# A change to a kernel

A Trainium2 kernel in Tile. Each change is traced through the code before it is run; then its result is given, and at the end why.

## The inputs

From the reference program:

~~~python
D_MODEL = 1024
BATCH = 1
SEQ = 512
DEPTH = 2
N_META = 16
EXPAND = 2
D_INNER = EXPAND * D_MODEL
GLA_HEADS = 4
GLA_DK = D_INNER // 2
GLA_DV = D_INNER
GLA_HK = GLA_DK // GLA_HEADS
GLA_HV = GLA_DV // GLA_HEADS
GLA_RANK = 16
GLA_TAU = 16.0
GLA_CHUNK = 64
GLA_PROJ = 2 * GLA_DK + GLA_DV + D_INNER + GLA_RANK
DIFF_HEAD_DIM = 128
DIFF_HEADS = D_INNER // (2 * DIFF_HEAD_DIM)
DIFF_PROJ = 4 * D_INNER
DIFF_QBLOCK = 128
REL_BUCKETS = 32
REL_MAX_EXACT = 16
REL_MAX_DIST = 128
EPS = 1e-6
N_GLA = (DEPTH + 1) // 2
N_DIFF = DEPTH // 2
kernel_name = "hybrid_gla_diffattn_meta_trunk"
_drawn_inputs = setup_inputs
def setup_inputs(seed: int = 0) -> dict:
    key = jax.random.key(seed)
    ks = jax.random.split(key, 16)
    nrm = jax.random.normal
    f32 = jnp.float32
    return {
        "x": nrm(ks[0], (BATCH, SEQ, D_MODEL), f32),
        "meta": nrm(ks[1], (N_META, D_MODEL), f32),
        "g_norm": 1.0 + 0.02 * nrm(ks[2], (DEPTH, D_MODEL), f32),
        "gla_w_in": nrm(ks[3], (N_GLA, D_MODEL, GLA_PROJ), f32) * D_MODEL ** -0.5,
        "gla_w_gate_up": nrm(ks[4], (N_GLA, GLA_RANK, GLA_DK), f32) * GLA_RANK ** -0.5,
        "gla_b_gate": 0.1 * nrm(ks[5], (N_GLA, GLA_DK), f32),
        "gla_gnorm": 1.0 + 0.02 * nrm(ks[6], (N_GLA, D_INNER), f32),
        "gla_w_out": nrm(ks[7], (N_GLA, D_INNER, D_MODEL), f32) * D_INNER ** -0.5,
        "diff_w_in": nrm(ks[8], (N_DIFF, D_MODEL, DIFF_PROJ), f32) * D_MODEL ** -0.5,
        "diff_lam": 0.1 * nrm(ks[9], (N_DIFF, 4, DIFF_HEAD_DIM), f32),
        "diff_gnorm": 1.0 + 0.02 * nrm(ks[10], (N_DIFF, 2 * DIFF_HEAD_DIM), f32),
        "diff_w_out": nrm(ks[11], (N_DIFF, D_INNER, D_MODEL), f32) * D_INNER ** -0.5,
        "rel_bias": 0.5 * nrm(ks[12], (REL_BUCKETS, DIFF_HEADS), f32),
        "g_final": 1.0 + 0.02 * nrm(ks[13], (D_MODEL,), f32),
    }
def setup_inputs(seed=0):
    import zlib
    import numpy as np
    out = dict(_drawn_inputs(seed))
    spreads = {}
    factors = {'gla_gnorm': 4.768, 'diff_gnorm': 8.0, 'g_final': 2.746}
    for name, (base, spread) in spreads.items():
        noise = np.random.default_rng([zlib.crc32(name.encode()), seed]).standard_normal(out[name].shape)
        drawn = base * np.exp(spread * noise) if base else spread * noise
        out[name] = __import__('jax').numpy.asarray(drawn.astype(out[name].dtype))
    for name, factor in factors.items():
        out[name] = (out[name] * factor).astype(out[name].dtype)
    return out
~~~

## The kernel

This version passes the check below. Parts that the changes do not touch are left out, as marked.

~~~python
import math
from collections import deque
from contextlib import ExitStack
import numpy as np
import concourse.bass as bass
import concourse.tile as tile
from concourse import mybir
from concourse._compat import with_exitstack
F32 = mybir.dt.float32
F32R = mybir.dt.float32r
I32 = mybir.dt.int32
AF = mybir.ActivationFunctionType
ALU = mybir.AluOpType
AX = mybir.AxisListType
PSUM = bass.MemoryType.PSUM
P = 128
D = 1024
NM = 16
M3 = 96
NR = 512
L = NM + NR
DI = 2048
KT = D // P
HT = L // 2
G_HEADS, G_HK, G_HV = 4, 256, 512
D_HEADS = 8
RANK = 16
EPS = 1e-6
LAM_INIT = 0.8 - 0.6 * math.exp(-0.3)
NEG = -1.0e30
DECAY_LIMIT = -60.0
NBUCK = 32
TLEN = 656
MASKS = ("diag", 1, 2, 4, 8, 16, 32, 64)
def shape_constants():
    ident = np.eye(P, dtype=np.float32)
    j, i = np.arange(P)[:, None], np.arange(P)[None, :]
    tri = (j <= i).astype(np.float32)
    levels = [ident]
    for s in MASKS[1:]:
        same = (j // (2 * s)) == (i // (2 * s))
# ... lines 42 to 48 left out
    for t in range(TLEN):
# ... lines 50 to 54 left out
        else:
            large = 16 + int(math.log(n / 16.0) / math.log(8.0) * 16 + 1e-9)
            hot[min(large, NBUCK - 1), t] = 1.0
    return {"ident": ident, "tri": tri, "levels": np.stack(levels), "hot": hot, "short": short}
class Weaver:
    def __init__(self):
        self.queue, self.late, self.left = deque(), [], 0.0
    def add(self, gen, us=0.0):
        self.queue.append(gen)
        self.left += us
        return gen
    def defer(self, us, fn):
        self.late.append([us, fn])
    def spent(self, us):
        for d in self.late:
            d[0] -= us
        while self.late and self.late[0][0] <= 0:
            self.late.pop(0)[1]()
    def fill(self, us):
        while us > 0 and self.queue:
            try:
                c = next(self.queue[0])
            except StopIteration:
                self.queue.popleft()
                continue
            us -= c
            self.left -= c
            self.spent(c)
    def finish(self, gen=None):
        while self.queue and (gen is None or gen in self.queue):
            self.fill(0.1)
    def settle(self):
        while self.late:
            if self.queue:
                self.fill(0.1)
            else:
                self.late.pop(0)[1]()
class Weights:
    def __init__(self, load, split):
        self.load, self.split = load, split
        self.todo, self.raws, self.ready = deque(), deque(), deque()
    def want(self, key, subs):
        for i, sub in enumerate(subs):
            self.todo.append((key if i == 0 else None, sub))
    def preload(self):
        self.raws.append(self.load(*self.todo[0][0]))
    def ahead(self):
        if self.todo:
            key, sub = self.todo.popleft()
            if key is not None:
                self.raw = self.raws.popleft() if self.raws else self.load(*key)
                nxt = next((k for k, _ in self.todo if k is not None), None)
                if nxt is not None:
                    self.raws.append(self.load(*nxt))
            self.ready.append(self.split(self.raw, *sub))
    def take(self):
        if not self.ready:
            self.ahead()
        w = self.ready.popleft()
        if not self.ready:
            self.ahead()
        return w
@with_exitstack
def trunk(ctx, tc, x, meta, g_norm, gla_w_in, gla_w_gate_up, gla_b_gate, gla_gnorm, gla_w_out,
          diff_w_in, diff_lam, diff_gnorm, diff_w_out, rel_bias, g_final,
          c_ident, c_tri, c_levels, c_hot, c_short, out):
    nc = tc.nc
    act, dve, pe, pool, sp = nc.scalar, nc.vector, nc.tensor, nc.gpsimd, nc.sync
    ctx.enter_context(tc.manual_schedule(engines={mybir.EngineType.PE}))
    x = x[0]
    g_w_in, g_w_up, g_b, g_gn, g_w_out = (
        gla_w_in[0], gla_w_gate_up[0], gla_b_gate, gla_gnorm[0], gla_w_out[0])
    d_w_in, d_lam, d_gn, d_w_out = diff_w_in[0], diff_lam[0], diff_gnorm[0], diff_w_out[0]
    cp = ctx.enter_context(tc.tile_pool(name="cp", bufs=1))
    wp = ctx.enter_context(tc.tile_pool(name="wp", bufs=2))
    dp = ctx.enter_context(tc.tile_pool(name="dp", bufs=2, space=bass.MemoryType.DRAM))
    pp_pool = ctx.enter_context(tc.tile_pool(name="pp", bufs=2, space=PSUM))
    ps_pool = ctx.enter_context(tc.tile_pool(name="ps", bufs=4, space=PSUM))
    xp = ctx.enter_context(tc.tile_pool(name="xp", bufs=1))
    kp = ctx.enter_context(tc.tile_pool(name="kp", bufs=1))
    uid = [0]
    def T(p, shape, dt, tag, **kw):
        uid[0] += 1
        return p.tile(shape, dt, tag=tag, name=f"{tag}_{uid[0]}", **kw)
    def pp_tile():
        return T(pp_pool, [P, 2, 512], F32, "pp")
    def ps_tile():
        return T(ps_pool, [P, 512], F32, "ps")
    def h2(t):
        return t.rearrange("p (a b) -> p a b", a=2)
    def split(hi, lo, src, scale=None):
        if scale is None:
            act.activation(hi, src, AF.Copy)
            dve.tensor_tensor(lo, src, hi.bitcast(F32), op=ALU.subtract)
        else:
            act.activation(hi, src, AF.Copy, scale=scale)
            dve.scalar_tensor_tensor(lo, src, scale, hi.bitcast(F32), op0=ALU.mult, op1=ALU.subtract)
    def load_w(w, r0, nk, c0):
        ncol = 2048 // nk
        t = T(wp, [P, nk, ncol], F32, "raw")
        sp.dma_start(t, w[r0:r0 + nk * P, c0:c0 + ncol].rearrange("(k p) c -> p k c", p=P))
        return t
    def split_w(raw, ca, into=None):
        nk, ncol = raw.shape[1], raw.shape[2] // 2
        wh, wl = into() if into else [T(wp, [P, nk, ncol], F32R, tag) for tag in ("wh", "wl")]
        for ks in (slice(0, nk // 2), slice(nk // 2, nk)):
            split(wh[:, ks, :], wl[:, ks, :], raw[:, ks, ca:ca + ncol])
        return wh, wl
    W = Weaver()
    ws = Weights(load_w, split_w)
    def mm3(ps, a, b, first=True, last=True):
        pairs = ((a[0], b[0]), (a[0], b[1]), (a[1], b[0]))
        for n, (l, r) in enumerate(pairs):
            pe.matmul(ps, l, r, start=first and n == 0, stop=last and n == 2)
    def split3(dst, src, lo, scale=None):
        kw = {} if scale is None else {"scale": scale}
        hi = dst[:32].bitcast(F32)
        act.activation(dst[:32], src, AF.Copy, **kw)
        act.activation(dst[96 - lo:128 - lo], src, AF.Copy, **kw)
        if scale is None:
            dve.tensor_tensor(dst[lo:lo + 32], src, hi, op=ALU.subtract)
        else:
            dve.scalar_tensor_tensor(dst[lo:lo + 32], src, scale, hi, op0=ALU.mult, op1=ALU.subtract)
    def project(w, xs, n0, nn, banks, ks=range(KT)):
        (wh, wl), (xh, xl) = w, xs
        nk = wh.shape[1]
        for k in ks:
            for n, (a, b) in enumerate(((wh, xh), (wh, xl), (wl, xh))):
                for i, bank in enumerate(banks):
                    pe.matmul(bank, a[:, k, :], b[:, k, n0 + i * nn:n0 + (i + 1) * nn],
                              start=k == 0 and n == 0, stop=k == nk - 1 and n == 2)
            yield 3 * len(banks) * max(nn / 2400.0, 0.107)
    def run(gen):
        for _ in gen:
            pass
    def rstd_of(dst, ss, n, np_=P):
        dve.tensor_scalar(dst, ss, 1.0 / n, EPS, op0=ALU.mult, op1=ALU.add)
        pool.tensor_tensor(dst, dst, mhalf[:np_, :dst.shape[1]], op=ALU.pow)
    BLK = [(0, NM)] + [(NM + P * b, P) for b in range(4)]
    class Head:
        pass
    xh = T(xp, [P, KT, L], F32R, "xh")
    xl = T(xp, [P, KT, L], F32R, "xl")
    xs = (xh, xl)
    b_all = T(kp, [P, KT, L], F32, "keep")
    gctx = ctx.enter_context(ExitStack())
    hp = gctx.enter_context(tc.tile_pool(name="hp", bufs=1))
    hT = T(hp, [P, KT, L], F32, "hT")
    gp = gctx.enter_context(tc.tile_pool(name="gp", bufs=1))
    tp = gctx.enter_context(tc.tile_pool(name="tp", bufs=5))
    def tmp():
        return T(tp, [P, L], F32, "t")
    ones = cp.tile([P, P], F32, name="ones")
    dve.memset(ones, 1.0)
    one1 = ones[:, 0:1]
    mhalf = cp.tile([P, 8], F32, name="mhalf")
    dve.memset(mhalf, -0.5)
    warm = ps_tile()
    for _ in range(12):
        pe.matmul(warm[:, :P], ones, ones, start=True, stop=True)
    ident = cp.tile([P, P], F32, name="ident")
    sp.dma_start(ident, c_ident)
    xt = []
    rows34 = cp.tile([34, P], F32, name="rows34")
    for b, tag in enumerate(("S", "qs", "ks", "qsh", "qsl")):
        t0, n = BLK[b]
        t = T(gp, [P, D], F32, tag)
        sp.dma_start(t[:n], meta if b == 0 else x[(b - 1) * P:b * P])
        xt.append(t)
        if b == 1:
            sp.dma_start(rows34[:16], g_norm.rearrange("l (k p) -> (l k) p", p=P))
            sp.dma_start(rows34[16:32], g_gn.rearrange("(k p) -> k p", p=P))
            sp.dma_start(rows34[32:34], d_gn.rearrange("(k p) -> k p", p=P))
    glr_raw = T(gp, [P, KT, RANK], F32, "a0")
    sp.dma_start(glr_raw, g_w_in[:, 6144:6160].rearrange("(k p) c -> p k c", p=P))
    def want_cols(w, cols):
        for c in cols:
            ws.want((w, 0, KT, c), [(0,), (P,)])
    want_cols(g_w_in, [2048, 2048 + 256])
    ws.preload()
    wup = T(gp, [P, D], F32, "S1")
    dve.memset(wup, 0.0)
    for r in (0, 32, 64):
        sp.dma_start(wup[r:r + RANK], g_w_up)
    for r in (16, 80):
        sp.dma_start(wup[r:r + 1], g_b)
    tri = cp.tile([P, P], F32, name="tri")
    sp.dma_start(tri, c_tri)
    short = cp.tile([32, NM + 2], F32, name="short")
    sp.dma_start(short, c_short)
    act.preload_act_table_set("natural_log_exp_and_others")
    glr = [T(gp, [P, KT, 96], F32R, tag) for tag in ("kd", "kdt0")]
    for t in glr:
        dve.memset(t.bitcast(F32), 0.0)
    gs = T(gp, [P, L], F32R, "a1")
    dve.memset(gs.bitcast(F32), 1.0)
    yt = [T(gp, [P, 4, L], F32, f"y{i}") for i in range(2)]
    xm0 = T(gp, [P, D], F32, "S0")
    sums0 = T(gp, [P, 10], F32, "sums0")
    raws = {}
    def squares(b):
        sq = T(gp, [P, D], F32, "z")
        n = BLK[b][1]
        act.activation(sq[:n], xt[b][:n], AF.Square, accum_out=sums0[:n, b:b + 1])
    def factor(b):
        n = BLK[b][1]
        rstd_of(sums0[:n, 5 + b:6 + b], sums0[:n, b:b + 1], D, n)
    def scaled(b):
        n = BLK[b][1]
        for i in range(2):
            o = yt[i][:, b - 1, :512] if b else xm0[:NM, i * 512:(i + 1) * 512]
            dve.tensor_scalar(o, xt[b][:n, i * 512:(i + 1) * 512], sums0[:n, 5 + b:6 + b], None, op0=ALU.mult)
    def raw_turn(b):
        n = BLK[b][1]
        raws[b] = [ps_tile().rearrange("p (k c) -> p k c", k=4) for _ in range(2)]
        for i, pt in enumerate(raws[b]):
            for k in range(4):
                pe.transpose(pt[:, k, :n], xt[b][:n, (4 * i + k) * P:(4 * i + k + 1) * P], ident[:n, :n])
    def raw_copy(b, i, eng):
        t0, n = BLK[b]
        o, pt = hT[:, 4 * i:4 * i + 4, t0:t0 + n], raws[b][i][:, :, :n]
        if eng is act:
            act.activation(o, pt, AF.Copy)
        else:
            dve.tensor_copy(o, pt)
    def turned(b, ks):
        for k in ks:
            pe.transpose(pts[k][:, (b - 1) * P:b * P], yt[k // 4][:, b - 1, k % 4 * P:(k % 4 + 1) * P], ident)
    with tc.manual_schedule(engines={mybir.EngineType.Activation, mybir.EngineType.DVE}):
        squares(0)
        factor(0)
        scaled(0)
        raw_turn(1)
        squares(1)
        pm = ps_tile()
        pe.transpose(pm[:, KT * NM:KT * NM + 34], rows34, ident[:34, :34])
        gains = cp.tile([P, 34], F32, name="gains")
        dve.tensor_copy(gains, pm[:, KT * NM:KT * NM + 34])
        g_sb = gains[:, :16].rearrange("p (l k) -> p l k", l=2)
        gn_sb, dg_sb = gains[:, 16:32], gains[:, 32:34]
        factor(1)
        pm = pm[:, :KT * NM].rearrange("p (k m) -> p k m", k=KT)
        for k in range(KT):
            pe.transpose(pm[:, k, :], xm0[:NM, k * P:(k + 1) * P], ident[:NM, :NM])
        raw_copy(1, 0, dve)
        squares(2)
        scaled(1)
        raw_copy(1, 1, act)
        xm = tmp()[:, :KT * NM].rearrange("p (k m) -> p k m", k=KT)
        dve.tensor_tensor(xm, pm, g_sb[:, 0, :].unsqueeze(2).to_broadcast([P, KT, NM]), op=ALU.mult)
        factor(2)
        squares(3)
        raw_turn(2)
        pq = [pp_tile() for _ in range(2)]
        pts = [pq[k // 2][:, k % 2, :] for k in range(4)]
        turned(1, range(4))
        split(xh[:, :, :NM], xl[:, :, :NM], xm)
        scaled(2)
        raw_copy(2, 1, act)
        raw_copy(2, 0, dve)
        turned(2, range(4))
        factor(3)
        squares(4)
        raw_turn(0)
        scaled(3)
        raw_copy(0, 0, act)
        raw_copy(0, 1, act)
        turned(3, range(4))
        for c in (0, 32, 64):
            split(glr[0][:, :, c:c + RANK], glr[1][:, :, c:c + RANK], glr_raw)
        factor(4)
        scaled(4)
        turned(4, range(4))
        for k in range(KT):
            if k >= 4:
                pts.append(ps_tile())
                for b in range(1, 5):
                    turned(b, [k])
            split(xh[:, k, NM:], xl[:, k, NM:], pts[k], scale=g_sb[:, 0, k:k + 1])
    wur = T(gp, [P, D], F32R, "kdt1")
    act.activation(wur, wup, AF.Copy)
    dve.tensor_tensor(wur[64:96], wup[64:96], wur[64:96].bitcast(F32), op=ALU.subtract)
    tri16 = cp.tile([P, P], F32R, name="tri16")
    dve.tensor_scalar(tri16, tri, 1.0 / 16.0, None, op0=ALU.mult)
    def proj_full(done, xs=xs):
        w = ws.take()
        pp = pp_tile()
        yield from project(w, xs, 0, HT, [pp[:, 0, :HT], pp[:, 1, :HT]])
        done(pp[:, :, :HT])
    def q_gla_qk(hd, s):
        c = 256 * hd
        want_cols(g_w_in, [c, 1024 + c])
        def gen():
            s.qs = T(gp, [P, 2, L], F32, "qs")
            s.ks = T(gp, [P, 2, L], F32, "ks")
            for dst, sc, sign in ((s.qs, 1.0 / 16.0, 1.0), (s.ks, 1.0, -1.0)):
                for i in range(2):
                    e = tmp()
                    src = b_all[:, 2 * hd + i, :]
                    if sign < 0:
                        dve.tensor_scalar(e, src, DECAY_LIMIT, None, op0=ALU.max)
                        src = e
                    act.activation(e, src, AF.Exp, scale=sign)
                    def done(pp):
                        dve.scalar_tensor_tensor(h2(dst[:, i, :]), pp, sc, h2(e), op0=ALU.mult, op1=ALU.mult)
                    yield from proj_full(done)
        return W.add(gen())
    def to_tokens(vt, blocks, c0, one=True):
        if one:
            pq = pp_tile()
            pt, pm = pq[:, 0, :], pq[:32, 1, :P]
        else:
            pt, pm = ps_tile(), ps_tile()[:32, :P]
        pe.transpose(pm, vt[:, c0:c0 + 32], ident)
        for b, (t0, n) in enumerate(blocks[1:]):
            pe.transpose(pt[:, b * P:(b + 1) * P], vt[:, t0:t0 + n], ident)
        return pt, pm
    def q_gla_v(hd, s):
        if hd:
            want_cols(g_w_in, [2048 + 512 * hd, 2048 + 512 * hd + 256])
        def gen():
            s.vm = T(gp, [M3, 512], F32R, "vm0")
            s.v = [T(gp, [P, 4, 512], F32R, f"v{i}") for i in range(2)]
            for m in range(4):
                def done(pp, m=m):
                    vt = tmp()
                    if hd:
                        act.activation(h2(vt), pp, AF.Copy)
                    else:
                        dve.tensor_copy(h2(vt), pp)
                    def post():
                        pt, pm = to_tokens(vt, BLK, 0, hd == 0)
                        cs = slice(m * P, (m + 1) * P)
                        split(s.v[0][:, :, cs], s.v[1][:, :, cs], pt.rearrange("p (b c) -> p b c", b=4))
                        split3(s.vm[:, cs], pm, 32, short[:, NM:NM + 1])
                    W.defer(1.4, post)
                yield from proj_full(done)
        return W.add(gen())
    def gla_gate(hd, s, m, src):
        e, zg = tmp(), tmp()
        act.activation(h2(e), src, AF.Tanh, scale=0.5)
        act.activation(h2(zg), src, AF.Copy, scale=gn_sb[:, 4 * hd + m:4 * hd + m + 1])
        dve.scalar_tensor_tensor(s.z[:, m, :], e, 1.0, zg, op0=ALU.add, op1=ALU.mult)
    def q_gla_z(hd, s, half, raw=False):
        want_cols(g_w_in, [4096 + 512 * hd + 256 * half])
        def gen():
            if half == 0:
                s.z = T(gp, [P, 4, L], F32, "z")
            for m in (2 * half, 2 * half + 1):
                def done(pp, m=m):
                    if raw:
                        dve.tensor_copy(h2(s.z[:, m, :]), pp)
                    else:
                        gla_gate(hd, s, m, pp)
                yield from proj_full(done)
        return W.add(gen())
    def q_gla_out(hd, s, sink=None):
        for i in range(2):
            ws.want((g_w_out, 512 * hd, 4, 512 * i), [(0,), (256,)])
        def gen():
            for c in range(4):
                wh, wl = ws.take()
                for mm in range(2):
                    m = 2 * c + mm
                    pp = pp_tile()
                    for k in range(4):
                        for n, (a, yy) in enumerate(((wh, s.y[0]), (wh, s.y[1]), (wl, s.y[0]))):
                            for i in range(2):
                                pe.matmul(pp[:, i, :HT], a[:, k, mm * P:(mm + 1) * P], yy[k][:, i * HT:(i + 1) * HT],
                                          start=k == 0 and n == 0, stop=k == 3 and n == 2)
                        yield 0.68
                    dve.tensor_tensor(h2(hT[:, m, :]), h2(hT[:, m, :]), pp[:, :, :HT], op=ALU.add)
                    if sink is not None:
                        sink(m)
        return W.add(gen())
    heads = [Head() for _ in range(G_HEADS)]
    q_gla_v(0, heads[0])
    q_gla_z(0, heads[0], 0, raw=True)
    pg = pp_tile()
    for k, _ in enumerate(project(glr, xs, 0, HT, [pg[:96, 0, :HT], pg[:96, 1, :HT]])):
        if k >= 4:
            W.fill(0.6)
    gh = T(gp, [P, L], F32R, "a0")
    act.activation(h2(gs[0:RANK]), pg[0:RANK, :, :HT], AF.Copy)
    dve.tensor_copy(h2(gs[64:64 + RANK]), pg[64:64 + RANK, :, :HT])
    act.activation(h2(gh[32:32 + RANK]), pg[32:32 + RANK, :, :HT], AF.Copy)
    dve.tensor_tensor(h2(gs[32:32 + RANK]), pg[32:32 + RANK, :, :HT], h2(gh[32:32 + RANK]).bitcast(F32), op=ALU.subtract)
    for b in (3, 4):
        raw_turn(b)
        raw_copy(b, 0, dve)
        raw_copy(b, 1, act)
    lgs = {}
    def decay_u(b):
        t0, n = BLK[b]
        e = T(gp, [P, D], F32, ("qs", "ks")[b % 2])
        lh = T(gp, [P, D], F32R, ("qsh", "S", "y0")[b % 3])
        ll = T(gp, [P, D], F32R, ("qsl", "S0", "y1")[b % 3])
        pus = [ps_tile() for _ in range(2)]
        for i, pu in enumerate(pus):
            pe.matmul(pu[:n], gs[:, t0:t0 + n], wur[:, 512 * i:512 * (i + 1)], start=True, stop=True)
            act.activation(e[:n, 512 * i:512 * (i + 1)], pu[:n], AF.Abs)
        act.activation(e[:n], e[:n], AF.Exp, scale=-1.0)
        act.activation(e[:n], e[:n], AF.Ln, bias=one1[:n])
        for i, pu in enumerate(pus):
            ei = e[:n, 512 * i:512 * (i + 1)]
            dve.scalar_tensor_tensor(ei, pu[:n], 0.0, ei, op0=ALU.min, op1=ALU.subtract)
        split(lh[:n], ll[:n], e[:n])
        lgs[b] = lh, ll
    def decay_sum(b):
        t0, n = BLK[b]
        lh, ll = lgs.pop(b)
        for i in range(2):
            pb = ps_tile().rearrange("p (k c) -> p k c", k=4)
            for k in range(4):
                cs = slice((4 * i + k) * P, (4 * i + k + 1) * P)
                pe.matmul(pb[:, k, :n], lh[:n, cs], tri16[:n, :n], start=True, stop=False)
                pe.matmul(pb[:, k, :n], ll[:n, cs], tri16[:n, :n], start=False, stop=True)
            dve.tensor_copy(b_all[:, 4 * i:4 * i + 4, t0:t0 + n], pb[:, :, :n])
    for b, us in enumerate((2.4, 4, 2.2, 2.2, 2.2, 0, 0)):
        if b < 5:
            decay_u(b)
            W.fill(us)
        if b >= 2:
            decay_sum(b - 2)
            W.fill((0, 0, 2.2, 2.2, 2.2, 3.5, 0)[b])
    eL = T(hp, [P, KT, 5], F32, "eL")
    act.activation(eL, b_all[:, :, NM - 1::P], AF.Exp)
    fl = T(hp, [P, 2], F32, "fl")
    dve.tensor_scalar(gn_sb, gn_sb, 0.5, None, op0=ALU.mult)
    dve.tensor_reduce(fl[:, 0:1], b_all[:, :, NM - 1::P], axis=AX.XY, op=ALU.min)
    dve.tensor_scalar(fl[:, 1:2], fl[:, 0:1], DECAY_LIMIT, None, op0=ALU.is_lt)
    W.fill(2.0)
    pf = ps_tile()
    pe.matmul(pf[0:1, 0:1], fl[:, 1:2], one1, start=True, stop=True)
    fi = T(hp, [1, 1], I32, "fi")
    dve.tensor_copy(fi, pf[0:1, 0:1])
    bdr = T(dp, [D_HEADS, TLEN], F32, "bdr")
    lam = cp.tile([P, 1], F32, name="lam")
    dgs = cp.tile([P, 2], F32, name="dgs")
    def second_layer_setup():
        tab = T(cp, [NBUCK + 1, D_HEADS], F32, "tab")
        dve.memset(tab, NEG)
        sp.dma_start(tab[:NBUCK], rel_bias)
        n = TLEN // 2
        hots = [tmp(), tmp()]
        for i in range(2):
            sp.dma_start(hots[i][:NBUCK + 1, :n], c_hot[:, i * n:(i + 1) * n])
        W.fill(4.0)
        for i in range(2):
            hot, bsb = hots[i], tmp()
            ps = ps_tile()
            pe.matmul(ps[:D_HEADS, :n], tab, hot[:NBUCK + 1, :n], start=True, stop=True)
            dve.tensor_copy(bsb[:D_HEADS, :n], ps[:D_HEADS, :n])
            sp.dma_start(bdr[:, i * n:(i + 1) * n], bsb[:D_HEADS, :n])
        lamb, lt = tmp()[:, :4 * P].rearrange("p (a b) -> p a b", a=4), tmp()[:, :2 * P].rearrange("p (a b) -> p a b", a=2)
        sp.dma_start(lamb, d_lam.partition_broadcast(P))
        dve.tensor_tensor(lt, lamb[:, 0::2, :], lamb[:, 1::2, :], op=ALU.mult)
        lam2 = T(cp, [P, 2], F32, "lam2")
        dve.tensor_reduce(lam2, lt, axis=AX.X, op=ALU.add)
        act.activation(lam2, lam2, AF.Exp)
        dve.tensor_tensor(lam, lam2[:, 0:1], lam2[:, 1:2], op=ALU.subtract)
        dve.tensor_scalar(lam, lam, LAM_INIT, None, op0=ALU.add)
        dve.tensor_scalar(dgs, dg_sb, 0.5 * (1.0 - LAM_INIT), None, op0=ALU.mult)
    def steep_scores(hd, s):
        qk = T(gp, [P, 2, L], F32, "qsh")
        acc = tmp()
        dve.memset(acc, 0.0)
        for i in range(2):
            bt = b_all[:, 2 * hd + i, :]
            for which in range(2):
                c = 1024 * which + 256 * hd + i * P
                raw = T(gp, [P, KT, P], F32, "S")
                sp.dma_start(raw, g_w_in[:, c:c + P].rearrange("(k p) c -> p k c", p=P))
                wt = [T(gp, [P, KT, P], F32R, f"S{j}") for j in range(2)]
                split(wt[0], wt[1], raw)
                pt = [ps_tile()[:, :HT] for _ in range(2)]
                run(project(wt, xs, 0, HT, pt))
                for j in range(2):
                    dve.tensor_scalar(qk[:, which, j * HT:(j + 1) * HT], pt[j], 1.0 / 16.0 if which == 0 else 1.0, None, op0=ALU.mult)
            e = tmp()
            for t0, n in BLK[:4]:
                dve.tensor_tensor(e[:, t0:t0 + n], bt[:, t0:t0 + n],
                                  bt[:, t0 + n - 1:t0 + n].to_broadcast([P, n]), op=ALU.subtract)
            act.activation(e[:, :400], e[:, :400], AF.Exp, scale=-1.0)
            dve.tensor_tensor(s.kd[:, i, :], qk[:, 1, :400], e[:, :400], op=ALU.mult)
            for lv, half in enumerate(MASKS):
                mk = T(tp, [P, P], F32, "mk", bufs=1)
                sp.dma_start(mk, c_levels[lv])
                for t0, n, nb in ((0, NM, 1), (NM, NR, 4)):
                    if half == "diag":
                        qe, ke = qk[:, 0, t0:t0 + n], qk[:, 1, t0:t0 + n]
                    else:
                        if 2 * half > n:
                            continue
                        g = 2 * half
                        e, ket = tmp(), tmp()
                        bv = bt[:, t0:t0 + n].rearrange("p (a g) -> p a g", g=g)
                        dve.tensor_tensor(e[:, :n].rearrange("p (a g) -> p a g", g=g), bv,
                                          bv[:, :, half - 1:half].to_broadcast([P, n // g, g]), op=ALU.subtract)
                        act.activation(e[:, :n], e[:, :n], AF.Abs)
                        act.activation(e[:, :n], e[:, :n], AF.Exp, scale=-1.0)
                        dve.tensor_tensor(ket[:, :n], qk[:, 1, t0:t0 + n], e[:, :n], op=ALU.mult)
                        dve.tensor_tensor(e[:, :n], qk[:, 0, t0:t0 + n], e[:, :n], op=ALU.mult)
                        qe, ke = e[:, :n], ket[:, :n]
                    ps = ps_tile()
                    c = n // nb
                    for b in range(nb):
                        pe.matmul(ps[:c, b * c:(b + 1) * c], ke[:, b * c:(b + 1) * c], qe[:, b * c:(b + 1) * c],
                                  start=True, stop=True)
                    r = tmp()
                    dve.tensor_tensor(r[:c, :n].rearrange("p (b c) -> p b c", b=nb),
                                      ps[:c, :n].rearrange("p (b c) -> p b c", b=nb),
                                      mk[:c, :c].unsqueeze(1).to_broadcast([c, nb, c]), op=ALU.mult)
                    dve.tensor_tensor(acc[:c, t0:t0 + n], acc[:c, t0:t0 + n], r[:c, :n], op=ALU.add)
        split(s.a[0], s.a[1], acc[:, NM:])
        pm = ps_tile()[:32, :NM]
        pe.matmul(pm, ident[:NM, :32], acc[:NM, :NM], start=True, stop=True)
        split3(s.am, pm, 64)
    def gla_scores(hd, s):
        s.a = [T(gp, [P, NR], F32R, f"a{i}") for i in range(2)]
        s.kd = T(gp, [P, 2, 400], F32, "kd")
        for i in range(2):
            dve.tensor_scalar(s.kd[:, i, :NM], s.ks[:, i, :NM], eL[:, 2 * hd + i, 0:1], None, op0=ALU.mult)
            dve.tensor_tensor(s.kd[:, i, NM:].rearrange("p (b c) -> p b c", b=3),
                              s.ks[:, i, NM:400].rearrange("p (b c) -> p b c", b=3),
                              eL[:, 2 * hd + i, 1:4].unsqueeze(2).to_broadcast([P, 3, P]), op=ALU.mult)
        s.am = T(gp, [M3, NM], F32R, "am")
        pm = ps_tile()[:32, :NM]
        for i in range(2):
            pe.matmul(pm, s.ks[:, i, :32], s.qs[:, i, :NM], start=i == 0, stop=i == 1)
        r = tmp()
        dve.tensor_tensor(r[:32, :NM], pm, short[:, :NM], op=ALU.mult)
        split3(s.am, r[:32, :NM], 64)
        ps = ps_tile()
        for b in range(4):
            cs = slice(NM + b * P, NM + (b + 1) * P)
            for i in range(2):
                pe.matmul(ps[:, b * P:(b + 1) * P], s.ks[:, i, cs], s.qs[:, i, cs], start=i == 0, stop=i == 1)
        r = tmp()[:, :NR]
        dve.tensor_tensor(r.rearrange("p (b c) -> p b c", b=4), ps.rearrange("p (b c) -> p b c", b=4),
                          tri.unsqueeze(1).to_broadcast([P, 4, P]), op=ALU.mult)
        split(s.a[0], s.a[1], r)
    def gla_ready(hd, s):
        s.q2 = [T(gp, [P, 2, L], F32R, t) for t in ("qsh", "qsl")]
        for i in range(2):
            split(s.q2[0][:, i, :], s.q2[1][:, i, :], s.qs[:, i, :])
        s.k2 = [T(gp, [P, 3, 256], F32R, f"kdt{i}") for i in range(2)]
        s.km = T(gp, [M3, 256], F32R, "km")
        s.an = T(gp, [M3, P], F32R, "an")
        km, pa = tmp(), ps_tile()[:32, :P]
        for i in range(2):
            pe.matmul(pa, s.kd[:, i, :32], s.qs[:, i, NM:NM + P], start=i == 0, stop=i == 1)
            dve.tensor_scalar(km[:, i * 32:(i + 1) * 32], s.kd[:, i, :32], eL[:, 2 * hd + i, 1:2], None, op0=ALU.mult)
        split3(s.an, pa, 64)
        W.fill(1.3)
        for i in range(2):
            pt, pm = ps_tile(), ps_tile()[:32, :P]
            cs = slice(i * P, (i + 1) * P)
            pe.transpose(pm, km[:, i * 32:(i + 1) * 32], ident)
            for b, (t0, n) in enumerate(BLK[1:4]):
                pe.transpose(pt[:, b * P:(b + 1) * P], s.kd[:, i, t0:t0 + n], ident)
            split3(s.km[:, cs], pm, 64)
            split(s.k2[0][:, :, cs], s.k2[1][:, :, cs], pt[:, :384].rearrange("p (b c) -> p b c", b=3))
    def gla_blocks(hd, s, fill, last):
        s.y = None
        S = T(gp, [P, 2, 512], F32, "S")
        def val(b):
            return [t[:, b - 1, :] for t in s.v]
        def update(b):
            t0, n = BLK[b]
            for i in range(2):
                pS = ps_tile()
                cs = slice(i * P, (i + 1) * P)
                mm3(pS, [t[:, b - 1, cs] for t in s.k2], val(b), True, b > 1)
                if b == 1:
                    pe.matmul(pS, s.km[:, cs], s.vm, start=False, stop=True)
                    dve.tensor_copy(S[:, i, :], pS)
                else:
                    dve.scalar_tensor_tensor(S[:, i, :], S[:, i, :], eL[:, 2 * hd + i, b:b + 1], pS,
                                             op0=ALU.mult, op1=ALU.add)
        def state():
            s.S = [T(gp, [P, 2, 512], F32R, f"S{i}") for i in range(2)]
            for i in range(2):
                split(s.S[0][:, i, :], s.S[1][:, i, :], S[:, i, :])
        def output(b):
            t0, n = BLK[b]
            po = ps_tile()
            if b == 0:
                pe.matmul(po[:NM], s.am, s.vm, start=True, stop=True)
            else:
                mm3(po, [t[:, t0 - NM:t0 - NM + P] for t in s.a], val(b), True, False)
                if b == 1:
                    pe.matmul(po, s.an, s.vm, start=False, stop=True)
                for i in range(2 if b > 1 else 0):
                    mm3(po, [t[:, i, t0:t0 + n] for t in s.q2], [t[:, i, :] for t in s.S], False, i == 1)
            on = tmp()[:, :512]
            st = T(tp, [P, 2], F32, "st")
            act.activation(on[:n], po[:n], AF.Square, accum_out=st[:n, 0:1])
            rstd_of(st[:n, 1:2], st[:n, 0:1], G_HV, n)
            act.activation(on[:n], po[:n], AF.Copy, scale=st[:n, 1:2])
            return on
        def take_y():
            if not last:
                y = [T(gp, [P, 4, L], F32R, f"y{i}") for i in range(2)]
                return [[t[:, m, :] for m in range(4)] for t in y], [(0, 4, y[0], y[1])]
            qk = [T(gp, [P, 2, L], F32R, tag) for tag in ("qs", "ks")]
            hi = [qk[m // 2][:, m % 2:m % 2 + 1, :] for m in range(4)]
            lo = [T(gp, [P, 1, L], F32R, "kd"), T(tp, [P, 1, L], F32R, "t"),
                  T(gp, [P, 1, L], F32R, "vm0"), T(gp, [P, 1, L], F32R, "vm1")]
            return [[t[:, 0, :] for t in hi], [t[:, 0, :] for t in lo]], [(m, m + 1, hi[m], lo[m]) for m in range(4)]
        def rows(b, on):
            t0, n = BLK[b]
            if b == 0:
                s.y, s.groups = take_y()
            pt = ps_tile()
            for m in range(4):
                pe.transpose(pt[:, m * n:(m + 1) * n], on[:n, m * P:(m + 1) * P], ident[:n, :n])
            y = tmp()[:, :512].rearrange("p (m c) -> p m c", m=4)
            dve.tensor_tensor(y[:, :, :n], pt[:, :4 * n].rearrange("p (m c) -> p m c", m=4),
                              s.z[:, :, t0:t0 + n], op=ALU.mult)
            for m0, m1, hi, lo in s.groups:
                split(hi[:, :, t0:t0 + n], lo[:, :, t0:t0 + n], y[:, m0:m1, :n])
        prev = None
        for b in range(5):
            if 0 < b < 4:
                update(b)
            W.fill(fill)
            if prev is not None:
                rows(b - 1, prev)
            prev = output(b)
            if 0 < b < 4:
                state()
            W.fill(fill)
        W.fill(2.0 if last else 1.0)
        rows(4, prev)
    W.finish()
    first = q_gla_qk(0, heads[0])
    q_gla_z(0, heads[0], 1, raw=True)
    W.finish(first)
    W.settle()
    steep = nc.values_load(fi[0:1, 0:1], min_val=0, max_val=P)
    for hd in range(G_HEADS):
        s = heads[hd]
        last = hd == G_HEADS - 1
        if hd:
# ... lines 700 to 706 left out
            else:
                W.fill(4.0)
        gla_scores(hd, s)
        W.fill(4.0)
        W.settle()
        with tc.If(steep > 0):
            steep_scores(hd, s)
        W.fill(2.0)
        gla_ready(hd, s)
        W.finish()
        W.settle()
        if hd == 0:
            for m in range(4):
                gla_gate(0, s, m, h2(s.z[:, m, :]))
        if not last:
            q_gla_qk(hd + 1, heads[hd + 1])
# ... lines 723 to 725 left out
        W.finish()
    xh2 = T(xp, [P, KT, L], F32R, "xh")
    xl2 = T(xp, [P, KT, L], F32R, "xl")
    xs2 = (xh2, xl2)
    hacc = T(kp, [P, 4, D], F32, "keep")
# ... lines 731 to 733 left out
    def boundary(m):
        split(xh2[:, m, :], xl2[:, m, :], hT[:, m, :], scale=g_sb[:, 1, m:m + 1])
        def post():
            if m % 4 == 0:
                pms[m // 4] = ps_tile()
            mc = m % 4 * P
            pt = ps_tile()
            for b in range(4):
                pe.transpose(pt[:, b * P:(b + 1) * P], hT[:, m, NM + b * P:NM + (b + 1) * P], ident)
            pe.transpose(pms[m // 4][:NM, mc:mc + P], hT[:, m, :NM], ident)
            act.activation(hacc[:, :, m * P:(m + 1) * P], pt.rearrange("p (b c) -> p b c", b=4), AF.Copy)
            if m % 4 == 3:
                i = m // 4
                for b in range(5):
                    n = BLK[b][1]
                    src = hacc[:, b - 1, 512 * i:512 * (i + 1)] if b else pms[i][:NM, :]
                    act.activation(tmp()[:n, :512], src, AF.Square, accum_out=sums[:n, i, b:b + 1])
        W.defer(2.6, post)
    def want_diff(c):
        ws.want((d_w_in, 0, KT, c), [(0,), (P,)])
    q_gla_out(G_HEADS - 1, s, boundary)
    want_diff(3 * DI)
    W.finish()
    z0 = pp_tile()
    zw = [ws.take(), ws.take()]
    for part in (range(6), range(6, KT)):
        for i in range(2):
            for c in project(zw[i], xs2, NM, NR, [z0[:, i, :]], part):
                W.spent(c)
    W.settle()
    gctx.close()
    ep = ctx.enter_context(tc.tile_pool(name="ep", bufs=2))
    gfin = T(ep, [P, D], F32, "gfin", bufs=1)
    sp.dma_start(gfin, g_final.partition_broadcast(P))
    def bias_tile(hd):
        t = T(ep, [P, L], F32, "T")
        row = bdr[hd:hd + 1, :]
        src = bass.AP(row.tensor, row.offset, [[1, P], [1, L]])
        sp.dma_start(t, src)
        return t
# ... lines 774 to 793 left out
    def bias_tile(hd):
        t = T(ep, [P, L], F32, "T")
        row = bdr[hd:hd + 1, :]
        src = bass.AP(row.tensor, row.offset, [[1, P], [1, L]])
        sp.dma_start(t, src)
        return t
    RBLK = [(NR, NM)] + [(NR - P * (j + 1), P) for j in range(4)]
    def proj_real(done):
        pp = pp_tile()
        for i in range(2):
            yield from project(ws.take(), xs2, NM, NR, [pp[:, i, :]])
        done(pp)
    def gate(s, pp):
        zt = T(ep, [P, 2, NR], F32, "zt", bufs=1)
        dve.tensor_tensor(zt, pp, rb[:, NM:].unsqueeze(1).to_broadcast([P, 2, NR]), op=ALU.mult)
        s.z = T(ep, [P, 2, NR], F32, "z")
        act.activation(s.z, zt, AF.Tanh, scale=0.5)
        for m in range(2):
            act.activation(zt[:, m, :], zt[:, m, :], AF.Copy, scale=dgs[:, m:m + 1])
        dve.scalar_tensor_tensor(s.z, s.z, 1.0, zt, op0=ALU.add, op1=ALU.mult)
    def q_diff_z(hd, s):
        want_diff(3 * DI + 256 * hd)
        return W.add(proj_real(lambda pp: gate(s, pp)), 10.4)
# ... lines 817 to 825 left out
                def done(pp, m=m):
                    vt = T(ep, [P, L], F32, "t", bufs=3)
                    dve.tensor_tensor(h2(vt[:, ::-1]), pp, h2(rb), op=ALU.mult)
                    def post():
                        pt, pm = to_tokens(vt, RBLK, L - 32)
                        cs = slice(m * P, (m + 1) * P)
                        split3(s.vm[:, cs], pm, 32, short[:, NM + 1:NM + 2])
                        split(s.v[0][:, :, cs], s.v[1][:, :, cs], pt.rearrange("p (b c) -> p b c", b=4))
                    W.defer(1.4, post)
# ... lines 835 to 838 left out
                def done(pp, i=i):
                    kt = T(ep, [P, L], F32, "t", bufs=3)
                    dve.tensor_tensor(h2(kt[:, ::-1]), pp, h2(rb), op=ALU.mult)
                    split(s.k[0][:, i, :], s.k[1][:, i, :], kt)
                yield from proj_full(done, xs2)
            def done_q(pp):
                s.q = [T(ep, [P, 2, NR], F32R, f"q{i}", bufs=1) for i in range(2)]
                split(s.q[0], s.q[1], pp)
            yield from proj_real(done_q)
        return W.add(gen(), 32.0)
    def diff_steps(hd, s, ys):
# ... lines 850 to 872 left out
        def turn(r):
            b, a = r.b, r.p[0]
            pt, pm = ps_tile(), ps_tile()
            for j in range(b + 1):
                pe.transpose(pt[:, j * P:(j + 1) * P], a[:, j * P:(j + 1) * P], ident)
            pe.transpose(pm[:32, :P], a[:, r.nk - 32:r.nk], ident)
            r.am = T(ep, [M3, P], F32R, "am")
            r.aT = [T(ep, [P, 512], F32R, f"aT{i}") for i in range(2)]
            w = (b + 1) * P
            split(r.aT[0][:, :w], r.aT[1][:, :w], pt[:, :w])
            split3(r.am, pm[:32, :P], 64)
        def values(r):
            b = r.b
            po = ps_tile()[:, :256]
            for j in range(b + 1):
                mm3(po, [r.aT[i][:, j * P:(j + 1) * P] for i in range(2)],
                    [s.v[i][:, b - j, :] for i in range(2)], j == 0, False)
            pe.matmul(po, r.am, s.vm, start=False, stop=True)
            r.on = T(ep, [P, 256], F32, "on")
            act.activation(r.on, po, AF.Square, accum_out=r.st[:, 6:7])
            rstd_of(r.st[:, 7:8], r.st[:, 6:7], 256)
            act.activation(r.on, po, AF.Copy, scale=r.st[:, 7:8])
        def rows(r):
            pt = ps_tile()
            for m in range(2):
                pe.transpose(pt[:, m * P:(m + 1) * P], r.on[:, m * P:(m + 1) * P], ident)
            y = T(ep, [P, 2, P], F32, "yt")
            cs = slice(r.ta, r.ta + P)
            dve.tensor_tensor(y, pt[:, :256].rearrange("p (m c) -> p m c", m=2), s.z[:, :, cs], op=ALU.mult)
            split(ys[0][:, :, cs], ys[1][:, :, cs], y)
        R = {}
        def A(b):
            R[b] = scores(b)
        return A, lambda b: turn(R[b]), lambda b: values(R[b]), lambda b: rows(R[b])
    def want_last(hd):
        t = []
        def into(c):
            if not t:
                t.extend(T(xp, [P, 4, D], F32R, tag) for tag in ("xh", "xl"))
            return [u[:, :, c:c + 256] for u in t]
        for i in range(2):
            ws.want((d_w_out, 256 * hd, 4, 512 * i), [(c, lambda c=512 * i + c: into(c)) for c in (0, 256)])
        return t
# ... lines 916 to 918 left out
        def gen():
            for c in range(4):
                wh, wl = ws.take()
                pp = pp_tile().rearrange("p a (b c) -> p (a b) c", b=2)
                for b in range(4):
                    for k in range(4):
                        y = [t[:, k % 2, b * P:(b + 1) * P] for t in yp[k // 2]]
                        mm3(pp[:, b, :], y, [wh[:, k, :], wl[:, k, :]], k == 0, k == 3)
                    yield 1.3
                hc = hacc[:, :, 256 * c:256 * (c + 1)]
                dve.tensor_tensor(hc, hc, pp, op=ALU.add)
# ... lines 930 to 955 left out
        def finish(i, cs):
            hc = hacc[:, b, cs]
            dve.tensor_tensor(hc, hc, ps[i], op=ALU.add)
            act.activation(o[:, cs], hc, AF.Square, accum_out=st[:, i:i + 1])
            if b == 0:
                dve.tensor_tensor(hg[:, cs], hc, gfin[:, cs], op=ALU.mult)
        return part
    W.left = 0.0
# ... lines 964 to 997 left out
    for _ in range(4):
# ... lines 999 to 1021 left out
_INS = ["x", "meta", "g_norm", "gla_w_in", "gla_w_gate_up", "gla_b_gate", "gla_gnorm", "gla_w_out",
        "diff_w_in", "diff_lam", "diff_gnorm", "diff_w_out", "rel_bias", "g_final"]
def build(shapes):
    import concourse.bacc as bacc
    nc = bacc.Bacc("TRN2", target_bir_lowering=False, num_devices=1)
    args = [nc.dram_tensor(f"in_{n}_dram", shp, F32, kind="ExternalInput").ap() for n, shp in shapes]
    args.append(nc.dram_tensor("out_0_dram", (1, NR, D), F32, kind="ExternalOutput").ap())
    with tile.TileContext(nc) as tc:
        trunk(tc, *args)
    return nc
def arrays_of(inputs):
    arrays = {n: np.ascontiguousarray(inputs[n]) for n in _INS}
    arrays.update(shape_constants())
    return arrays
def kernel(**inputs):
    from concourse.bass_utils import run_bass_kernel_spmd
    arrays = arrays_of(inputs)
    nc = build([(n, a.shape) for n, a in arrays.items()])
    r = run_bass_kernel_spmd(nc, [{f"in_{n}_dram": a for n, a in arrays.items()}], core_ids=[0])
    return r.results[0]["out_0_dram"]
~~~

## The check

Each version is built for the chip and then run in the instruction-level simulator with its race detector on. The run must end, and the outputs must be finite and agree with the reference within bounds. A version can fail by a data race, a semaphore race, a deadlock, NaN or inf, wrong values, a read of memory that it has not written, or a refusal by the build. The simulator fills memory that was never written with NaN and refuses most reads of bytes that still belong to an earlier tile. Tile gives a tile its slot at its first write; tiles of one tag take their slots in the order in which the code first writes them, while other ready work may be reordered; a deadlock over slots is found when the kernel is built.

## Change 1, to the kernel above

~~~diff
--- before.py
+++ after.py
@@ -210,21 +210,21 @@
     mhalf = cp.tile([P, 8], F32, name="mhalf")
     dve.memset(mhalf, -0.5)
     warm = ps_tile()
-    for _ in range(12):
-        pe.matmul(warm[:, :P], ones, ones, start=True, stop=True)
+    def warm_up(n):
+        for _ in range(n):
+            pe.matmul(warm[:, :P], ones, ones, start=True, stop=True)
+    warm_up(10)
     ident = cp.tile([P, P], F32, name="ident")
     sp.dma_start(ident, c_ident)
     xt = []
-    rows34 = cp.tile([34, P], F32, name="rows34")
+    grows = T(gp, [16, P], F32, "vm0")
     for b, tag in enumerate(("S", "qs", "ks", "qsh", "qsl")):
         t0, n = BLK[b]
         t = T(gp, [P, D], F32, tag)
         sp.dma_start(t[:n], meta if b == 0 else x[(b - 1) * P:b * P])
         xt.append(t)
-        if b == 1:
-            sp.dma_start(rows34[:16], g_norm.rearrange("l (k p) -> (l k) p", p=P))
-            sp.dma_start(rows34[16:32], g_gn.rearrange("(k p) -> k p", p=P))
-            sp.dma_start(rows34[32:34], d_gn.rearrange("(k p) -> k p", p=P))
+        if b == 2:
+            sp.dma_start(grows, g_norm.rearrange("l (k p) -> (l k) p", p=P))
     glr_raw = T(gp, [P, KT, RANK], F32, "a0")
     sp.dma_start(glr_raw, g_w_in[:, 6144:6160].rearrange("(k p) c -> p k c", p=P))
     def want_cols(w, cols):
@@ -242,6 +242,10 @@
     sp.dma_start(tri, c_tri)
     short = cp.tile([32, NM + 2], F32, name="short")
     sp.dma_start(short, c_short)
+    gn_sb = cp.tile([P, 16], F32, name="gn_sb")
+    sp.dma_start(gn_sb, g_gn.rearrange("(k p) -> p k", p=P))
+    dg_sb = cp.tile([P, 2], F32, name="dg_sb")
+    sp.dma_start(dg_sb, d_gn.rearrange("(k p) -> p k", p=P))
     act.preload_act_table_set("natural_log_exp_and_others")
     glr = [T(gp, [P, KT, 96], F32R, tag) for tag in ("kd", "kdt0")]
     for t in glr:
@@ -259,9 +263,9 @@
     def factor(b):
         n = BLK[b][1]
         rstd_of(sums0[:n, 5 + b:6 + b], sums0[:n, b:b + 1], D, n)
-    def scaled(b):
+    def scaled(b, halves=range(2)):
         n = BLK[b][1]
-        for i in range(2):
+        for i in halves:
             o = yt[i][:, b - 1, :512] if b else xm0[:NM, i * 512:(i + 1) * 512]
             dve.tensor_scalar(o, xt[b][:n, i * 512:(i + 1) * 512], sums0[:n, 5 + b:6 + b], None, op0=ALU.mult)
     def raw_turn(b):
@@ -286,56 +290,49 @@
         scaled(0)
         raw_turn(1)
         squares(1)
-        pm = ps_tile()
-        pe.transpose(pm[:, KT * NM:KT * NM + 34], rows34, ident[:34, :34])
-        gains = cp.tile([P, 34], F32, name="gains")
-        dve.tensor_copy(gains, pm[:, KT * NM:KT * NM + 34])
-        g_sb = gains[:, :16].rearrange("p (l k) -> p l k", l=2)
-        gn_sb, dg_sb = gains[:, 16:32], gains[:, 32:34]
         factor(1)
-        pm = pm[:, :KT * NM].rearrange("p (k m) -> p k m", k=KT)
+        pm = ps_tile()[:, :KT * NM].rearrange("p (k m) -> p k m", k=KT)
         for k in range(KT):
             pe.transpose(pm[:, k, :], xm0[:NM, k * P:(k + 1) * P], ident[:NM, :NM])
         raw_copy(1, 0, dve)
         squares(2)
         scaled(1)
+        factor(2)
         raw_copy(1, 1, act)
-        xm = tmp()[:, :KT * NM].rearrange("p (k m) -> p k m", k=KT)
-        dve.tensor_tensor(xm, pm, g_sb[:, 0, :].unsqueeze(2).to_broadcast([P, KT, NM]), op=ALU.mult)
-        factor(2)
-        squares(3)
-        raw_turn(2)
         pq = [pp_tile() for _ in range(2)]
         pts = [pq[k // 2][:, k % 2, :] for k in range(4)]
         turned(1, range(4))
-        split(xh[:, :, :NM], xl[:, :, :NM], xm)
+        raw_turn(2)
+        squares(3)
         scaled(2)
+        factor(3)
+        turned(2, range(4))
+        warm_up(3)
+        scaled(3)
+        turned(3, range(4))
+        squares(4)
+        factor(4)
+        pt = ps_tile()
+        pe.transpose(pt[:, :16], grows, ident[:16, :16])
+        g_sb = cp.tile([P, 2, KT], F32, name="g_sb")
+        dve.tensor_copy(g_sb, pt[:, :16].rearrange("p (l k) -> p l k", l=2))
+        xm = tmp()[:, :KT * NM].rearrange("p (k m) -> p k m", k=KT)
+        dve.tensor_tensor(xm, pm, g_sb[:, 0, :].unsqueeze(2).to_broadcast([P, KT, NM]), op=ALU.mult)
+        raw_copy(2, 0, act)
         raw_copy(2, 1, act)
-        raw_copy(2, 0, dve)
-        turned(2, range(4))
-        factor(3)
-        squares(4)
-        raw_turn(0)
-        scaled(3)
-        raw_copy(0, 0, act)
-        raw_copy(0, 1, act)
-        turned(3, range(4))
-        for c in (0, 32, 64):
-            split(glr[0][:, :, c:c + RANK], glr[1][:, :, c:c + RANK], glr_raw)
-        factor(4)
+        warm_up(3)
         scaled(4)
         turned(4, range(4))
+        split(xh[:, :, :NM], xl[:, :, :NM], xm)
         for k in range(KT):
             if k >= 4:
                 pts.append(ps_tile())
                 for b in range(1, 5):
                     turned(b, [k])
             split(xh[:, k, NM:], xl[:, k, NM:], pts[k], scale=g_sb[:, 0, k:k + 1])
-    wur = T(gp, [P, D], F32R, "kdt1")
-    act.activation(wur, wup, AF.Copy)
-    dve.tensor_tensor(wur[64:96], wup[64:96], wur[64:96].bitcast(F32), op=ALU.subtract)
-    tri16 = cp.tile([P, P], F32R, name="tri16")
-    dve.tensor_scalar(tri16, tri, 1.0 / 16.0, None, op0=ALU.mult)
+            if k == 1:
+                for c in (0, 32, 64):
+                    split(glr[0][:, :, c:c + RANK], glr[1][:, :, c:c + RANK], glr_raw)
     def proj_full(done, xs=xs):
         w = ws.take()
         pp = pp_tile()
@@ -430,16 +427,22 @@
     heads = [Head() for _ in range(G_HEADS)]
     q_gla_v(0, heads[0])
     q_gla_z(0, heads[0], 0, raw=True)
-    pg = pp_tile()
-    for k, _ in enumerate(project(glr, xs, 0, HT, [pg[:96, 0, :HT], pg[:96, 1, :HT]])):
-        if k >= 4:
-            W.fill(0.6)
-    gh = T(gp, [P, L], F32R, "a0")
-    act.activation(h2(gs[0:RANK]), pg[0:RANK, :, :HT], AF.Copy)
-    dve.tensor_copy(h2(gs[64:64 + RANK]), pg[64:64 + RANK, :, :HT])
-    act.activation(h2(gh[32:32 + RANK]), pg[32:32 + RANK, :, :HT], AF.Copy)
-    dve.tensor_tensor(h2(gs[32:32 + RANK]), pg[32:32 + RANK, :, :HT], h2(gh[32:32 + RANK]).bitcast(F32), op=ALU.subtract)
-    for b in (3, 4):
+    with tc.manual_schedule(engines={mybir.EngineType.Activation, mybir.EngineType.DVE}):
+        pg = pp_tile()
+        for k, _ in enumerate(project(glr, xs, 0, HT, [pg[:96, 0, :HT], pg[:96, 1, :HT]])):
+            if k >= 4:
+                W.fill(0.6)
+        gh = T(gp, [P, L], F32R, "a0")
+        act.activation(h2(gs[0:RANK]), pg[0:RANK, :, :HT], AF.Copy)
+        dve.tensor_copy(h2(gs[64:64 + RANK]), pg[64:64 + RANK, :, :HT])
+        act.activation(h2(gh[32:32 + RANK]), pg[32:32 + RANK, :, :HT], AF.Copy)
+        dve.tensor_tensor(h2(gs[32:32 + RANK]), pg[32:32 + RANK, :, :HT], h2(gh[32:32 + RANK]).bitcast(F32), op=ALU.subtract)
+    wur = T(gp, [P, D], F32R, "kdt1")
+    act.activation(wur, wup, AF.Copy)
+    dve.tensor_tensor(wur[64:96], wup[64:96], wur[64:96].bitcast(F32), op=ALU.subtract)
+    tri16 = cp.tile([P, P], F32R, name="tri16")
+    dve.tensor_scalar(tri16, tri, 1.0 / 16.0, None, op0=ALU.mult)
+    for b in (0, 3, 4):
         raw_turn(b)
         raw_copy(b, 0, dve)
         raw_copy(b, 1, act)
~~~

### Trace

1. The diff, hunk by hunk.
 - `warm_up(n)` wraps the warming matmuls into `warm` (tag `ps`, PSUM, 4 slots). It is called with 10 here and twice with 3 later.
 - `rows34` goes. `grows` [16,128] in `gp`, tag `vm0`, is loaded by DMA at b == 2.
 - `gn_sb` [128,16] and `dg_sb` [128,2] become `cp` tiles, loaded by strided DMAs.
 - `scaled` gains a `halves` argument.
 - The ACT/DVE manual block is reordered. `gains` goes, `g_sb` comes from a new `ps` tile `pt`, block 0's raw turn leaves, and the `glr` split moves to k == 1.
 - The `glr` projection enters a manual ACT/DVE block. `wur` and `tri16` move after it, and `raw_turn(0)` joins the loop over 3 and 4.

2. `ps` slots are counted in code order. `warm` takes one. `raw_turn(1)` takes two (r1a, r1b) and `pm` takes the fourth. `raw_turn(2)` needs two more, while `warm` is still to be written by `warm_up(3)`. The frees come from `raw_copy(1, 0, dve)` and `raw_copy(1, 1, act)`, both written earlier. They need only the transposes of `raw_turn(1)` and earlier items on their own queues. So r2a and r2b take the slots of r1a and r1b.

3. Then `pt = ps_tile()` is first written by `pe.transpose(pt[:, :16], grows, ...)`. Which slot can it get? At that line `warm` has one more `warm_up(3)` after `pt` on the same in-order PE. `pm` is read by the `xm` multiply, which needs `g_sb`, which needs `pt`. Neither can free first. r2a and r2b are read by `raw_copy(2, 0, act)` and `raw_copy(2, 1, act)`, which stand below `pt` in the text. Five tiles are thus live in text order with four slots.

4. Is that a cycle? The ACT queue is `squares(0)`, `squares(1)`, `squares(2)`, `raw_copy(1,1)`, `squares(3)`, `squares(4)`, `raw_copy(2,0)`, `raw_copy(2,1)`. The squares read `xt`, which comes from DMA, and write `z`, which is freed by ACT alone. `raw_copy(2,0)` needs `raw_turn(2)`, which is earlier on PE. Nothing before it on ACT needs `pt`, `g_sb` or `xm`. So r2a is released with PE waiting at `pt`, and `pt` takes that slot. This rests on ordering being per engine and on a release depending only on the tile's accessors with slots taken from a free pool. A ring would instead have asked r2a for `warm`'s slot.

5. DVE order in the same block: the factors and `scaled(0)` to `scaled(3)`, with `raw_copy(1,0)` among them, then the `factor(4)` step, the `g_sb` copy, `xm`, `scaled(4)`, then the lo halves. `scaled(3)` waits for the pool power of `factor(3)`, which waits for `squares(3)` on ACT, which has no PE wait beyond `raw_copy(1,1)`. `factor(4)` waits for `squares(4)`. The `g_sb` copy waits for `pt`, whose slot is released by ACT.
 PE order: `turned(3)` needs `scaled(3)`, then `pt`, then `warm_up(3)`, and `turned(4)` needs `scaled(4)`. On DVE that comes after `xm`, which needs `pt`, already earlier on PE. No edge points backwards.

6. The `pts` tail. k = 4 to 7 take four `ps` tiles. `warm` is free after the last `warm_up(3)`, `pm` after `xm`, r2b after `raw_copy(2,1)` and `pt` after the `g_sb` copy. All precede them. The two `pp` tiles of `pq` hold k = 0..3 and are freed by their splits. `pg` is the next `pp` user.

7. Is PSUM data correct where warming interleaves with transposes? `warm[:, :P]` lies in its own bank, nobody reads it, and each matmul has `start=True`. By the Trainium skill's PSUM page a starting matmul clears bits over its own bank only, so neither `pts` nor `pm` is touched. The transposes add to no earlier partial sum.

8. `grows`: the rearrange `"l (k p) -> (l k) p"` gives 16 rows (2 × 8) of 128, and the tile is [16,128], all written. The transpose by `ident[:16, :16]` gives [128,16], viewed as l = 2, k = 8. `g_sb[:, 0, :]` and later `g_sb[:, 1, m:m + 1]` match that layout. Tag `vm0` is next written by `split3(s.vm...)`, a deferred post of the first head. It waits for `grows` to be released at the `pt` transpose, which is far earlier on PE. `gp` exists before this line.

9. `gn_sb` by `"(k p) -> p k"` puts element k·128 + p at [p,k], the layout the transposed rows gave. `dg_sb` likewise has two columns. Are the strided loads legal? The Trainium skill's DMA page says a strided last dim lowers to one descriptor per element. That is 2,048 elements over 16 engines, about 128 each, far below 65,535. It costs time only; whether the builder objects to such a pattern the page does not say. The first access after the load is `dve.tensor_scalar(gn_sb, gn_sb, 0.5...)`, in place. Head 0's z projections are raw, so `gla_gate` reads the halved value. `dg_sb` is read in `second_layer_setup`. Both orders are tracked.

10. `glr` split at k == 1: `glr_raw` (tag `a0`) is read there. `gh`, also `a0`, is written after the projection, so the release is earlier on every queue. The zero memsets of `glr` and the three column writes are a tracked overwrite. The projection's matmuls come later and read finished bytes.

11. The second manual block. k = 4..7 call `W.fill(0.6)`. One yield of `project` with two banks is 6 × 264/2400 = 0.66, so each call runs one step, and four steps of the first `proj_full` run; `done` is not reached. The `take` inside splits two weights into two `wh`/`wl` slots with no wait on a third. On ACT these splits come first, then `gs[0:16]` and `gh`; on DVE the lo halves, the `gs[64:80]` copy and the subtraction. The subtraction waits for `gh`, which waits for PE and for earlier ACT items. PE's fill matmuls wait on the splits, which depend on the raw DMAs only. `pp` holds `pg` and one more, two in all. No loop forms.

12. `wur` moved: tag `kdt1` has no earlier user. It is written whole by ACT, rows 64..95 are rewritten in place by DVE, and the first matmul to read it is in `decay_u(0)`, below. `wup` stays in `S1` until then; head 0's `S1` comes much later. `tri16` is first read in `decay_sum`.

13. `raw_turn(0)` moved: it reads `xt[0][:16]` in tag `S`. The next `S` writer is `decay_u(1)`, below it. It writes [128, k, 16], and `raw_copy` fills hT columns 0..15, not read before `q_gla_out` of head 0. Blocks 3 and 4 fill the rest; 1 and 2 were filled earlier. Three turns of two `ps` tiles recycle through copies already written above each reuse. `yt`, reused at `decay_u(2)`, is last read by `turned` in the block.

14. Space: `rows34` (512 bytes) and `gains` (136) go. `gn_sb`, `dg_sb` and `g_sb` add 64, 8 and 64, so usage does not grow. `grows` fits inside `vm0`.

15. Weighing. The values keep their layout and every new name is written before it is read. The riskiest access is the first write of `pt`, with five `ps` tiles live in text order. It is closed by `raw_copy(2, 0, act)`, which can run ahead of it on ACT. The residual risk is a slot deadlock in the build if that order were enforced across engines, and a builder check on the strided loads. The forecast is a pass.

Verdict before the run: it passes the check (chance of passing: 75 in 100).

### Result

The version passed the check.

## Why change 1 passed

A near version read memory that it had not written, or went out of bounds:

~~~text
RuntimeError: Attempt to read data for sbuf tensor hT_4_83 (id: 9) accessed memory that's partially uninitialized
~~~

From that version to this one:

~~~diff
--- before.py
+++ after.py
@@ -443,5 +443,5 @@
     tri16 = cp.tile([P, P], F32R, name="tri16")
     dve.tensor_scalar(tri16, tri, 1.0 / 16.0, None, op0=ALU.mult)
-    for b in (3, 4):
+    for b in (0, 3, 4):
         raw_turn(b)
         raw_copy(b, 0, dve)
~~~

The change takes `raw_turn(0)` and both `raw_copy(0, ...)` calls out of the ACT/DVE manual block, so block 0 of `hT`, columns 0 to 15, needs another writer. `for b in (0, 3, 4):` supplies it. Blocks 1 and 2 are still copied in the manual block, so with 0, 3 and 4 the coverage is 16 + 4 × 128 = 528 columns, the whole of L, in all eight k slices.

The near version has `for b in (3, 4):`. Nothing then writes `hT[:, :, 0:16]`. The message names `hT_4_83` as "partially uninitialized", which fits those 16 columns. It does not name the reader. Likely that is `dve.tensor_tensor(h2(hT[:, m, :]), h2(hT[:, m, :]), pp[:, :, :HT], op=ALU.add)` in head 0's output, which reads all 528 columns.

The deciding rule is that the simulator refuses most reads of unwritten bytes; the message shows it for `hT`. In the kernel before the change, `raw_copy(0, 0, act)` and `raw_copy(0, 1, act)` in the manual block wrote those columns. The moved turn still finds its source: `xt[0]` keeps tag `S` until `decay_u(1)`, which the code writes after the loop.

On a chip. No chip run of this version is shown, and a pass in the simulator leaves that open.

The trace in hindsight. The forecast was right. Step 13 decided it: it sees that `raw_turn(0)` fills hT columns 0..15 before `q_gla_out` of head 0 and that blocks 1 to 4 fill the rest. Step 15 ranks the `pt` slot as the riskiest access, whereas the recorded failure beside this version is in the access of step 13. Step 4 depended on slots coming from any released tile rather than in ring order, and step 9 left open a builder objection to the strided `gn_sb` and `dg_sb` loads. The result settles both for the build and the simulator. The place where `second_layer_setup` is called is left out, so the read of `dg_sb` was placed without its line.

To carry over. When a change moves the copy of one block of a tile from one place to another, add up the column ranges of all remaining writers against the tile's full width before the first whole-width read, and check that the source's tag is not reused before the new place.
